# Conditioned sequence trunk with S5, gated linear attention and feed-forward layers

A Trainium2 kernel in Tile, and a series of changes to it. Each change is traced through the code, then its result is given.

The kernel keeps the residual stream of 512 tokens by 1024 channels as eight SBUF tiles `xT`, and computes normalisation, S5 scans, gated chunk recurrences and feed-forward products on them. Large products split each fp32 operand into a high and a low part, and `proj` sums three TensorE products per block in a PSUM bank. The conditioning vector is multiplied with `ada_w`: `ada_first` does the first scale and shift in two halves, part on VectorE and part on TensorE, and `ada_run` does the rest in steps between other work. Temporary tiles share slots by tag, with the counts in `SLOTS`, and PSUM tiles come from the pools `pm` and `pa`. Data dependencies come from the tracked accesses; `tc.issue_after` and the chain in `tact` add queue order only.

## The inputs

The reference program's inputs, by name, type and shape:

~~~text
x: float32 [1, 512, 1024]
c: float32 [1, 1024]
ada_w: float32 [2, 1024, 6144]
ada_b: float32 [2, 6144]
norm_mix_g: float32 [2, 1024]
norm_ffn_g: float32 [2, 1024]
ev_w_in: float32 [1, 1024, 2560]
ev_w_out: float32 [1, 1024, 1024]
s5_lam_re: float32 [1, 32, 64]
s5_lam_im: float32 [1, 32, 64]
s5_b_re: float32 [1, 32, 64, 16]
s5_b_im: float32 [1, 32, 64, 16]
s5_c_re: float32 [1, 32, 16, 64]
s5_c_im: float32 [1, 32, 16, 64]
s5_d: float32 [1, 512]
s5_log_step: float32 [1, 32]
s5_w_glu: float32 [1, 512, 512]
s5_b_glu: float32 [1, 512]
hg_lb_logits: float32 [3, 512]
hg_norm_g: float32 [1, 128]
od_w_in: float32 [1, 1024, 3072]
od_w_a1: float32 [1, 1024, 16]
od_w_a2: float32 [1, 16, 512]
od_b_a: float32 [1, 512]
gla_norm_g: float32 [1, 256]
od_w_out: float32 [1, 1024, 1024]
ffn_w1: float32 [2, 1024, 2816]
ffn_w3: float32 [2, 1024, 2816]
ffn_w2: float32 [2, 2816, 1024]
final_norm_g: float32 [1024]
~~~

## The kernel

This version passes the check below. Parts that the changes do not touch are left out, as marked.

~~~python
import math
from contextlib import ExitStack, nullcontext
import concourse.bass as bass
import concourse.tile as tile
from concourse import mybir
from concourse._compat import with_exitstack
F32 = mybir.dt.float32
F32R = mybir.dt.float32r
U32 = mybir.dt.uint32
U8 = mybir.dt.uint8
I32 = mybir.dt.int32
AF = mybir.ActivationFunctionType
ALU = mybir.AluOpType
AX = mybir.AxisListType
P = 128
D = 1024
T = 512
KT = D // P
NB = T // P
HID = 2816
S5W = 512
EPS = 1e-6
SLOTS = {"n": 4, "X": 4, "sc": 2, "r": 8, "s": 16, "t": 13}
TABLES = {
    AF.Silu: "silu_and_others", AF.Sin: "silu_and_others", AF.Sigmoid: "sigmoid_and_others",
    AF.Exp: "natural_log_exp_and_others", AF.Ln: "natural_log_exp_and_others",
    AF.Gelu_apprx_tanh: "gelu_apprx_tanh_and_others", AF.Sqrt: "sqrt_and_others",
}
TH = (slice(0, T // 2), slice(T // 2, T))
LEVELS = (1, 2, 4, 8, 16, 32, 64)
MAGIC = 12582912.0
TWO_PI = 6.2831850051879883
# ... lines 33 to 36 left out
def trunk(
    ctx: ExitStack,
    tc: tile.TileContext,
    x, c, ada_w, ada_b, norm_mix_g, norm_ffn_g, ev_w_in, ev_w_out,
    s5_lam_re, s5_lam_im, s5_b_re, s5_b_im, s5_c_re, s5_c_im, s5_d, s5_log_step,
    s5_w_glu, s5_b_glu, hg_lb_logits, hg_norm_g, od_w_in, od_w_a1, od_w_a2, od_b_a,
    gla_norm_g, od_w_out, ffn_w1, ffn_w3, ffn_w2, final_norm_g,
    cst, lmask, out,
):
    nc = tc.nc
    x = x[0]
    out = out[0]
    cp = ctx.enter_context(tc.tile_pool(name="cp", bufs=1))
    wp = ctx.enter_context(tc.tile_pool(name="wp", bufs=3))
    xp = ctx.enter_context(tc.tile_pool(name="xp", bufs=1))
    hp = ctx.enter_context(tc.tile_pool(name="hp", bufs=2))
    tp = ctx.enter_context(tc.tile_pool(name="tp", bufs=1))
    ap = ctx.enter_context(tc.tile_pool(name="ap", bufs=2))
    sp = ctx.enter_context(tc.tile_pool(name="sp", bufs=4))
    pm = ctx.enter_context(tc.tile_pool(name="pm", bufs=4, space=bass.MemoryType.PSUM))
    pa = ctx.enter_context(tc.tile_pool(name="pa", bufs=2, space=bass.MemoryType.PSUM))
    def tt(name, tag, shape=(P, T), dtype=F32):
        return tp.tile(list(shape), dtype, tag=tag, name=name, bufs=SLOTS[tag])
    def sm(name, shape, dtype=F32, bufs=4):
        return sp.tile(list(shape), dtype, name=name, tag=name, bufs=bufs)
    def const(name, shape, dtype=F32):
        return cp.tile(list(shape), dtype, name=name, tag=name)
    def mm_ps(name, shape=(P, T)):
        return pm.tile(list(shape), F32, tag="mm", name=name)
    def ps_a(name, shape=(P, T)):
        return pa.tile(list(shape), F32, tag="a", name=name)
    def ps_b(name, shape=(P, T)):
        return pa.tile(list(shape), F32, tag="b", name=name)
    V, A, G, PE = nc.vector, nc.scalar, nc.gpsimd, nc.tensor
    def act(o, i, f, **kw):
        return A.activation(out=o, in_=i, func=f, **kw)
    table = {"set": None, "last": None}
    order = mybir.DependencyInfo(mybir.DependencyClass.NoSync, mybir.DependencyReason.DATA)
    def tact(o, i, f, **kw):
        def queue(new):
            if table["last"] is not None:
                tc.add_manual_dep(new.ins, table["last"].ins.name, order, reason="table sets in order")
            table["last"] = new
        if table["set"] != TABLES[f]:
            table["set"] = TABLES[f]
            queue(A.preload_act_table_set(TABLES[f]))
        ins = act(o, i, f, **kw)
        queue(ins)
        return ins
    def ttv(e, o, a, b, op):
        e.tensor_tensor(out=o, in0=a, in1=b, op=op)
    def tsv(e, o, a, s1, op0, s2=None, op1=None):
        if s2 is None:
            e.tensor_scalar(out=o, in0=a, scalar1=s1, scalar2=None, op0=op0)
        else:
            e.tensor_scalar(out=o, in0=a, scalar1=s1, scalar2=s2, op0=op0, op1=op1)
    def stt(o, a, s, b, op0, op1):
        V.scalar_tensor_tensor(out=o, in0=a, scalar=s, in1=b, op0=op0, op1=op1)
# ... lines 95 to 100 left out
    xin = hp.tile([P, NB, D], F32, tag="h", name="xin", bufs=2)
# ... lines 102 to 145 left out
    def ada_loads():
        for l, pieces in later:
            n = 2 * len(pieces)
            r = P // n
            src = ada_w[l].rearrange("(k z r) n -> k r z n", z=2, r=r)
            for k in range(4 * n):
                wr = wp.tile([P, 2, T], F32, tag="ar", name=f"ar{l}{pieces[0]}{k}", bufs=2)
                for g in range(n):
                    c0 = pieces[g // 2] * D + g % 2 * T
                    nc.sync.dma_start(out=wr[g * r : g * r + r], in_=src[k, :, :, c0 : c0 + T])
                for j in range(2):
                    yield wr[:, j, :]
    def ada_run():
        loads = ada_loads()
        nxt = [next(loads) for _ in range(2)]
        for l, pieces in later:
            n = 2 * len(pieces)
            acc = ap.tile([P, T], F32, tag="acc", name=f"acc{l}{pieces[0]}", bufs=1)
# ... lines 164 to 178 left out
            for j, i in enumerate(pieces):
                c0 = i * 8
                ttv(V, mod[:, l, c0 : c0 + 8], fp[:, j * 8 : j * 8 + 8], cols1[:, l * 48 + c0 : l * 48 + c0 + 8], ALU.add)
                if i in (1, 4):
                    g0 = 96 + (i // 4) * 16 + l * 8
                    stt(gsc[:, l * 2 + i // 4, :], mod[:, l, c0 : c0 + 8], 1.0, cols1[:, g0 : g0 + 8], ALU.add, ALU.mult)
                done.add((l, i))
            yield
# ... lines 187 to 189 left out
    def ada_steps():
        n, upto = pace
        for _ in range(n):
            if len(done) < 2 + upto:
                next(ada, None)
    def ada_need(*ps):
        while not done.issuperset(ps):
            next(ada)
    pace = [0, 0]
    xT = [xp.tile([P, T], F32, name=f"x{m}", tag=f"x{m}") for m in range(KT)]
    def wraw(src, nk, name, cols=P):
        raw = wp.tile([P, nk, cols], F32, tag="raw", name=f"raw_{name}", bufs=3)
        nc.sync.dma_start(out=raw, in_=src.rearrange("(k p) n -> p k n", p=P))
        return raw
    def wsplit(raw, nk, name, cols=P, e=nc.vector):
        hi = wp.tile([P, nk, cols], F32R, tag="whi", name=f"whi_{name}", bufs=3)
        act(hi, raw, AF.Copy)
        lo = wp.tile([P, nk, cols], F32R, tag="wlo", name=f"wlo_{name}", bufs=3)
        ttv(e, lo, raw, hi.bitcast(F32), ALU.subtract)
        return hi, lo
    def wload(src, nk, name, cols=P):
        w = wsplit(wraw(src, nk, name, cols), nk, name, cols)
        ada_steps()
        return w
    def split(e, src, name, th, tl):
        hi = tt(f"hi_{name}", th, dtype=F32R)
        lo = tt(f"lo_{name}", tl, dtype=F32R)
        act(hi, src, AF.Copy)
        ttv(e, lo, src, hi.bitcast(F32), ALU.subtract)
        return hi, lo
    def blocks(w, cols=slice(0, P)):
        return [tuple(z[:, k, cols] for z in w) for k in range(w[0].shape[1])]
    def proj(ps, ws, acts, ts=slice(0, T), ks=None):
        n = len(ws)
        for i, ((hi, lo), (ah, al)) in enumerate(zip(ws, acts, strict=True)):
            if ks and i not in ks:
                continue
            PE.matmul(ps, lhsT=hi, rhs=ah[:, ts], start=(i == 0), stop=False)
            PE.matmul(ps, lhsT=hi, rhs=al[:, ts], start=False, stop=False)
            ins = PE.matmul(ps, lhsT=lo, rhs=ah[:, ts], start=False, stop=(i == n - 1))
        return ins
    def proj_halves(todo, acts):
        for ts in TH:
            for ps, ws in todo:
                proj(ps[:, ts], ws, acts, ts)
    def proj_tok(src, acts, name):
        half = KT // 2
        ws = [wload(src[i * half * P : (i + 1) * half * P, :], half, f"{name}{i}", 2 * P) for i in range(2)]
        res = []
        for b0 in range(0, NB, 2):
            ps = mm_ps(f"{name}{b0}", (P, 2, 2 * P))
            for i in range(2):
                o = ps[:, i, :]
                s = slice((b0 + i) * P, (b0 + i + 1) * P)
                for k in range(KT):
                    ah, al = acts[k]
                    hi, lo = (z[:, k % half, :] for z in ws[k // half])
                    PE.matmul(o, lhsT=ah[:, s], rhs=hi, start=(k == 0), stop=False)
                    PE.matmul(o, lhsT=ah[:, s], rhs=lo, start=False, stop=False)
                    PE.matmul(o, lhsT=al[:, s], rhs=hi, start=False, stop=(k == KT - 1))
# ... lines 250 to 252 left out
    G.memset(eps, EPS)
    def inv_rms(name, ss, n, table=True):
        rs, t, v = (sm(f"{name}{i}", ss.shape) for i in ("rs", "nt", "nv"))
        if table:
# ... lines 257 to 268 left out
    def norm_stats(name, z):
        ts, nb, pst, tag = TH[z], NB // 2, (ps_a, ps_b)[z], "nX"[z]
        sums = tt(f"na_{name}", tag, (P, 2, T // 2))
        for m in range(KT):
            sq = sums[:, m] if m < 2 else tt(f"nsq_{name}{m}", tag, (P, T // 2))
            act(sq, xT[m][:, ts], AF.Square)
            if 1 < m < KT - 1:
                i = int(m not in (2, 4))
                ttv(V if i and not z else G, sums[:, i], sums[:, i], sq, ALU.add)
        parts = [sums[:, 0], sums[:, 1], sq]
        ps = pst(f"nst_{name}", (P, nb + 1, P))
        rb, st = ps[:, 0:nb, :], ps[:, nb, 0:nb]
        for i, q in enumerate(parts):
            for b in range(nb):
                PE.matmul(st, lhsT=q[:, b * P : (b + 1) * P], rhs=eb[:, b, 0:nb],
                          start=(i == 0 and b == 0), stop=(i == len(parts) - 1 and b == nb - 1))
        rs = inv_rms("n", st, D)
        dg = tt(f"ndg_{name}", tag, (P, nb, P))
        for b in range(nb):
            tsv(V, dg[:, b, :], ident, rs[:, b : b + 1], ALU.mult)
            PE.matmul(rb[:, b, :], lhsT=ones, rhs=dg[:, b, :], start=True, stop=True)
        return rb.rearrange("p b t -> p (b t)")
    def norm_parts(name):
        hh = hp.tile([P, KT, T], F32R, tag="h", name=f"hhi_{name}", bufs=2)
        hl = hp.tile([P, KT, T], F32R, tag="h", name=f"hlo_{name}", bufs=2)
        return [(hh[:, m, :], hl[:, m, :]) for m in range(KT)]
    def norm_out(xn, parts, q, l, base, m):
        hh, hl = parts[m]
        gain, shift = gsc[:, q, m : m + 1], mod[:, l, base + m : base + m + 1]
        act(hh, xn, AF.Identity, scale=gain, bias=shift)
        t = tt(f"ht{l}{m}", "t")
        stt(t, xn, gain, hh.bitcast(F32), ALU.mult, ALU.subtract)
        return V.tensor_scalar(out=hl, in0=t, scalar1=shift, scalar2=None, op0=ALU.add)
    def norm_mod(q, l, base, name, parts, z):
        ada_need((l, base // 8), (l, base // 8 + 1))
        rb = norm_stats(f"{name}{z}", z)
        ts = TH[z]
        for m in range(KT):
            hh, hl = (i[:, ts] for i in parts[m])
            shift = mod[:, l, base + m : base + m + 1]
            hf = tt(f"hf_{name}{z}{m}", "nX"[z], (P, T // 2))
            stt(hf, rb, gsc[:, q, m : m + 1], xT[m][:, ts], ALU.mult, ALU.mult)
            act(hh, hf, AF.Identity, bias=shift)
            stt(hl, hf, shift, hh.bitcast(F32), ALU.add, ALU.subtract)
    def ada_first_loads(half):
        tags = iter("s" * 15 + "n")
        ws = []
        for k in range(KT):
            for i in (1, 0):
                w = tt(f"ar0{i}{half}{k}", next(tags))
                nc.sync.dma_start(out=w, in_=ada_w[0, k * P : (k + 1) * P, i * D + half * T : i * D + half * T + T])
                ws.append(w)
        return ws
    def after(ins):
        return tc.issue_after(ins.ins) if ins is not None else nullcontext()
    def ada_first(half, ws, rows=(), n=KT):
        acc = tt(f"acc01{half}", "sc")
        acs = tt(f"acc00{half}", "X") if n < KT else None
        fp = ps_a(f"row{half}")
        row = fp[0:1, :]
        last = None
        for k in range(KT):
            c_ = cond[:, k : k + 1]
            if k == 0:
                tsv(V, acc, ws[0], c_, ALU.mult)
            else:
                stt(acc, ws[2 * k], c_, acc, ALU.mult, ALU.add)
            if k < n:
                ins = PE.matmul(row, lhsT=c_, rhs=ws[2 * k + 1], start=(k == 0), stop=(k == n - 1))
            elif k == n:
                tsv(V, acs, ws[2 * k + 1], c_, ALU.mult)
            else:
                stt(acs, ws[2 * k + 1], c_, acs, ALU.mult, ALU.add)
            if k + 1 in rows:
                last = rows[k + 1](ins)
        rsb = tt(f"rsb{half}", "sc")[0:1, :]
        act(rsb, row, AF.Copy)
        with after(last):
            for m in range(4):
                PE.matmul(fp[:, m : m + 1], lhsT=acc[:, m * P : (m + 1) * P], rhs=ones[:, 0:1], start=True, stop=True)
            for m in range(4):
                o = fp[:, 4 + m : 5 + m]
                ins = PE.matmul(o, lhsT=rsb[:, m * P : (m + 1) * P], rhs=ones[0:1, 0:1], start=True, stop=acs is None)
                if acs is not None:
                    ins = PE.matmul(o, lhsT=acs[:, m * P : (m + 1) * P], rhs=ones[:, 0:1], start=False, stop=True)
        for i in range(2):
            c0 = i * 8 + half * 4
            ttv(V, mod[:, 0, c0 : c0 + 4], fp[:, 4 - 4 * i : 8 - 4 * i], cols1[:, c0 : c0 + 4], ALU.add)
        V.scalar_tensor_tensor(
            out=gsc[:, 0, half * 4 : half * 4 + 4], in0=mod[:, 0, 8 + half * 4 : 12 + half * 4], scalar=1.0,
            in1=cols1[:, 96 + half * 4 : 100 + half * 4], op0=ALU.add, op1=ALU.mult)
        return ins
    def residual(ps, m, l, i, ts=slice(0, T)):
        ada_need((l, i))
        gate = mod[:, l, 8 * i + m : 8 * i + m + 1]
        stt(xT[m][:, ts], ps, gate, xT[m][:, ts], ALU.mult, ALU.add)
    msk = const("msk", [P, len(LEVELS) * 64], U8)
    cidx = tt("cidx", "X", (P, P))
    nc.scalar.dma_start(out=cidx, in_=cst[:, P + 2 : 2 * P + 2])
    mrow = tt("mrow", "X", (P, len(LEVELS) * 64))
    nc.scalar.dma_start(out=mrow, in_=lmask)
    V.tensor_copy(out=msk, in_=mrow)
    def core(os, name, Q, K, F, vw, dv, tag, pst, nw):
        sc = tt(f"sc_{name}", "sc", (P, NB, P))
        ps = pst(f"dgp_{name}", (P, NB, P))
        for w in range(NB):
            s = slice(w * P, (w + 1) * P)
            PE.matmul(ps[:, w, :], lhsT=K[:, s], rhs=Q[:, s], start=True, stop=True)
        e0 = tt(f"e0_{name}", tag)
        ttv(V, e0, Q, F, ALU.mult)
        ttv(V, sc, ps, ident.unsqueeze(1).to_broadcast([P, NB, P]), ALU.mult)
        tots = tt(f"tot_{name}", "X")
        tot, t0 = F, 0
        for li, b in enumerate(LEVELS):
            n = T // (2 * b)
            qv, kv = (z.rearrange("p (n b) -> p n b", b=2 * b) for z in (e0, K))
            ps = pst(f"lv_{name}{b}", (P, NB, 64))
            nb = 64 // b
            nk = P - b
            for w in range(NB):
                PE.matmul(
                    ps[0:nk, w, :].rearrange("p (n b) -> p n b", b=b),
                    lhsT=K[:, w * P : w * P + nk],
                    rhs=qv[:, w * nb : (w + 1) * nb, b:], start=True, stop=True,
                )
            t2 = tot.rearrange("p (n i) -> p n i", i=2)
            ttv(V, kv[:, :, :b], kv[:, :, :b], t2[:, :, 1:2].to_broadcast([P, n, b]), ALU.mult)
            ttv(V, qv[:, :, b:], qv[:, :, b:], t2[:, :, 0:1].to_broadcast([P, n, b]), ALU.mult)
            tot = tots[:, t0 : t0 + n]
            t0 += n
            ttv(V, tot, t2[:, :, 0], t2[:, :, 1], ALU.mult)
            if b >= 32:
                for i in range(0, n // NB):
                    k0 = 2 * b * i
                    act(sc[k0 : k0 + b, :, k0 + b : k0 + 2 * b], ps[k0 : k0 + b, :, i * b : i * b + b], AF.Copy)
            else:
                V.copy_predicated(
                    out=sc[0:nk].rearrange("p w (n b) -> p (w n) b", b=2 * b)[:, :, b:],
                    mask=msk[0:nk, li * 64 : (li + 1) * 64].unsqueeze(1).to_broadcast([nk, NB, 64])
                    .rearrange("p w (n b) -> p w n b", b=b),
                    data=ps[0:nk].rearrange("p w (n b) -> p (w n) b", b=b),
                )
            yield
        el, kh = tot, K.rearrange("p (w t) -> p w t", t=P)
# ... lines 413 to 415 left out
        kt = tt(f"kT_{name}", "X", (P, 3, P))
        act(kt, ps, AF.Copy)
        st = [None]
        for w in range(3):
            ps = pst(f"st_{name}{w}", (P, dv))
            PE.matmul(ps, lhsT=kt[:, w, :], rhs=vw(w), start=True, stop=True)
            if w * dv % (2 * P) == 0:
                S2 = sm("S", [P, 2 * P])
            S = S2[:, w * dv % (2 * P) :][:, 0:dv]
            if w == 0:
                V.tensor_copy(out=S, in_=ps)
            else:
                stt(S, st[w], el[:, w : w + 1], ps, ALU.mult, ALU.add)
            st.append(S)
        yield
        for w0 in range(0, NB, nw):
            po = pst(f"o_{name}{w0}", (P, nw, dv))
            for w in range(w0, w0 + nw):
# ... lines 434 to 438 left out
    def in_step(*runs):
        runs = list(runs)
        while runs:
            runs = [r for r in runs if next(r, runs) is not runs]
    def head_out(name, os, gate, dv, rtag, pst, table):
        res = [tuple(tt(f"{i}_y_{name}{v}", rtag, dtype=F32R) for i in ("hi", "lo")) for v in range(dv // P)]
        def run():
            for po, ws in os:
                n = len(ws)
                ts = slice(ws[0] * P, (ws[-1] + 1) * P)
                ss = sm("ss", [P, n])
                y = tt(f"y_{name}{ws[0]}", "X", (P, n, dv))
                for i in range(n):
                    act(y[:, i, :], po[:, i, :], AF.Square, accum_out=ss[:, i : i + 1])
                rs = inv_rms("h", ss, dv, table)
                for i, w in enumerate(ws):
                    stt(y[:, i, :], po[:, i, :], rs[:, i : i + 1], gate(w), ALU.mult, ALU.mult)
                for v, (hi, lo) in enumerate(res):
                    ps = pst(f"yT_{name}{v}{ws[0]}", (P, n * P))
                    for i in range(n):
                        PE.transpose(ps[:, i * P : (i + 1) * P], y[:, i, v * P : (v + 1) * P], ident)
                    act(hi[:, ts], ps, AF.Copy)
                    ttv(V, lo[:, ts], ps, hi[:, ts].bitcast(F32), ALU.subtract)
                yield
# ... lines 463 to 480 left out
    def s5_params():
        A_, B_ = prow[:, 2, :], prow[:, 3, :]
# ... lines 483 to 546 left out
        L = const("s5L", [P, 2, 16, 5])
# ... lines 548 to 560 left out
    def s5_in_out_loads():
        bn = wp.tile([P, 2, 16, 16], F32, tag="ar", name="bn", bufs=2)
        cn = wp.tile([P, 2, 4, 2, 64], F32, tag="ar", name="cn", bufs=2)
        for i, src in enumerate((s5_b_re, s5_b_im)):
            nc.sync.dma_start(out=bn[:, i], in_=src[0].rearrange("(j g) p h -> (g p) j h", g=2))
        for i, src in enumerate((s5_c_re, s5_c_im)):
            for g in range(2):
                nc.sync.dma_start(out=cn[:, i, :, g, :], in_=src[0].rearrange("(q g) h p -> (g h) q p", g=8))
        return [bn[:, i] for i in range(2)], cn
    def s5_in_out(prm, bn, cn):
        cr, ci = prm[1:3]
        crb, cib = (z.unsqueeze(2).to_broadcast([P, 16, 16]) for z in (cr, ci))
        bb = []
        for i in range(2):
            u = const(f"s5b{i}", [P, 16, 16])
            v = tt(f"bv{i}", "s", (P, 16, 16))
            ttv(G, u, bn[i], crb, ALU.mult)
            ttv(G, v, bn[1 - i], cib, ALU.mult)
            ttv(G, u, u, v, ALU.add if i else ALU.subtract)
            bb.append(u)
        Cc = const("s5c", [P, 2, 16, 16])
        for i in range(2):
            z = cn[:, i]
            ps = ps_b(f"cps{i}", (P, 4, 4, 2, 16))
            for q in range(4):
                PE.transpose(ps[:, q].rearrange("p j g h -> p (j g h)"), z[:, q].rearrange("p g s -> p (g s)"), ident)
            ps = ps.rearrange("p q j g h -> p (q j) g h")
            for g, hs in enumerate(halves):
                act(Cc[hs, i], ps[hs, :, g, :], AF.Copy, scale=1.0 - 2.0 * i)
        return bb, Cc
    zeros = {}
    def zeroed(name):
        if name not in zeros:
            zeros[name] = tt(f"{name}z", "s", (P, 4, 4, 32))
            G.memset(zeros[name], 0.0)
        return zeros[name]
    def s5_mats(q):
        L, pc = prm[0], prm[6]
        bb, Cc = bc
        js = slice(q * 4, q * 4 + 4)
        def cmul(xr, xi, k0, neg, name):
            sh = [P, 4, 4, 16]
            xr, xi = (z.unsqueeze(2).to_broadcast(sh) for z in (xr, xi))
            lr, li = (L[:, z, js, k0 : k0 + 4].unsqueeze(3).to_broadcast(sh) for z in (0, 1))
            t = [tt(f"{name}{q}{z}", "s", (P, 2, 4, 4, 16)) for z in "ab"]
            ttv(G, t[0][:, 0], xr, lr, ALU.mult)
            ttv(G, t[0][:, 1], xi, li, ALU.mult)
            ttv(G, t[0][:, 0], t[0][:, 0], t[0][:, 1], ALU.add if neg else ALU.subtract)
            ttv(G, t[1][:, 0], xi, lr, ALU.mult)
            ttv(G, t[1][:, 1], xr, li, ALU.mult)
            ttv(G, t[1][:, 0], t[1][:, 0], t[1][:, 1], ALU.subtract if neg else ALU.add)
            dst = [zeroed(f"{name}d{i}") for i in range(2)]
            for i in range(2):
                for g, hs in enumerate(halves):
                    act(dst[i][hs, :, :, g * 16 : g * 16 + 16], t[i][hs, 0], AF.Copy)
            return [z.rearrange("p j k c -> p j (k c)") for z in dst]
        B = cmul(bb[0][:, js, :], bb[1][:, js, :], 0, False, "B")
        W = cmul(Cc[:, 0, js, :], Cc[:, 1, js, :], 1, True, "W")
        mp = ps_b(f"M{q}", (P, 4, 16))
        for j in range(4):
            for i in range(2):
                PE.matmul(mp[:, j, :], lhsT=B[i][:, j, :], rhs=Cc[:, i, q * 4 + j, :], start=(i == 0), stop=(i == 1))
        mv = sm("s5M", [P, 4, 2, 16], bufs=1)
        ttv(V, mv, mp.unsqueeze(2).to_broadcast([P, 4, 2, 16]),
            gpar.unsqueeze(1).unsqueeze(3).to_broadcast([P, 4, 2, 16]), ALU.mult)
        mv = mv.rearrange("p j g h -> p j (g h)")
        Km = zeroed("K")
        dk = sm("dk", [32, 4, 32], bufs=1)
        ttv(V, dk, ident[0:32, 0:32].unsqueeze(1).to_broadcast([32, 4, 32]),
            pc[0:32, 64 + q * 4 : 68 + q * 4].unsqueeze(2).to_broadcast([32, 4, 32]), ALU.mult)
        ttv(V, dk, mv[0:32], dk, ALU.add)
        for k in range(4):
            for s in range(4 - k):
                r = 3 - s
                act(Km[32 * r : 32 * r + 32, :, s + k, :], dk if k == 0 else mv[32 * k : 32 * k + 32], AF.Copy)
        Wn = []
        for i in range(2):
            ps = ps_b(f"wnp{q}{i}", (P, 4, P))
            for j in range(4):
                PE.transpose(ps[:, j, :], B[i][:, j, :], ident)
            w = tt(f"wn{q}{i}", "s", (P, 4, P))
            act(w, ps, AF.Copy)
            Wn.append(w)
        return Km, Wn, W
    def s5_tables(q):
        fh, fl = prm[4:6]
        js = slice(q * 4, q * 4 + 4)
        shp = [P, 4, P]
        cb = cidx.unsqueeze(1).to_broadcast(shp)
        ph = tt(f"ph{q}", "r", shp)
        cosT = tt(f"cos{q}", "r", shp)
        ttv(G, ph, fh[:, js].unsqueeze(2).to_broadcast(shp), cb, ALU.mult)
        tsv(V, cosT, ph, MAGIC, ALU.add, MAGIC, ALU.subtract)
        ttv(G, ph, ph, cosT, ALU.subtract)
        ttv(G, cosT, fl[:, js].unsqueeze(2).to_broadcast(shp), cb, ALU.mult)
        ttv(G, ph, ph, cosT, ALU.add)
        tsv(V, ph, ph, 0.5, ALU.min, -0.5, ALU.max)
        act(cosT, ph, AF.Abs)
        tact(cosT, cosT, AF.Sin, scale=-TWO_PI, bias=hpic)
        tact(ph, ph, AF.Sin, scale=TWO_PI)
        return cosT, ph
    def s5_block(q, uT, mats, rot):
        rho = prm[3]
        Km, Wn, (Wr, Wi) = mats
        cosT, sinT = rot
        shp = [P, 4, P]
        U = tt(f"U{q}", "X" if q < 3 else "s", (P, 4, P))
        for j in range(4):
            for s in range(4):
                r = 3 - s
                act(U[32 * r : 32 * r + 32, j, :], uT[32 * j : 32 * j + 32, s:T:4], AF.Copy)
        vps = []
        for i in range(2):
            ps = ps_b(f"vps{q}{i}", (P, 4, P))
            for j in range(4):
                PE.matmul(ps[:, j, :], lhsT=Wn[i][:, j, :], rhs=U[:, j, :], start=True, stop=True)
            vps.append(ps)
        t = [tt(f"rz{q}{z}", "s", shp) for z in "abcd"]
        ttv(V, t[0], vps[0], cosT, ALU.mult)
        ttv(V, t[1], vps[1], sinT, ALU.mult)
        ttv(V, t[2], vps[1], cosT, ALU.mult)
        ttv(V, t[3], vps[0], sinT, ALU.mult)
        ttv(V, t[0], t[0], t[1], ALU.add)
        ttv(G, t[2], t[2], t[3], ALU.subtract)
        z = [t[1], t[3]]
        for i in range(2):
            for j in range(4):
                V.tensor_tensor_scan(
                    out=z[i][:, j, :], data0=rho[:, q * 4 + j : q * 4 + j + 1].to_broadcast([P, P]),
                    data1=t[2 * i][:, j, :], initial=0.0, op0=ALU.mult, op1=ALU.add)
        ttv(V, t[0], z[0], cosT, ALU.mult)
        ttv(G, t[2], z[1], sinT, ALU.mult)
        ttv(V, t[0], t[0], t[2], ALU.subtract)
        ttv(V, z[0], z[0], sinT, ALU.mult)
        ttv(G, z[1], z[1], cosT, ALU.mult)
        ttv(V, z[0], z[0], z[1], ALU.add)
        yp = ps_b(f"yp{q}", (P, 4, P))
        for j in range(4):
            PE.matmul(yp[:, j, :], lhsT=Km[:, j].rearrange("p t c -> p (t c)"), rhs=U[:, j, :], start=True, stop=False)
            PE.matmul(yp[:, j, 1:], lhsT=Wr[:, j, :], rhs=t[0][:, j, 0 : P - 1], start=False, stop=False)
            PE.matmul(yp[:, j, 1:], lhsT=Wi[:, j, :], rhs=z[0][:, j, 0 : P - 1], start=False, stop=True)
        yf = tt(f"yf{q}", "r")
        for j in range(4):
            for s in range(4):
                act(yf[32 * j : 32 * j + 32, s:T:4], yp[32 * s : 32 * s + 32, j, :], AF.Copy)
        return yf
    def s5_glu(yf):
        wg = []
        for i in range(2):
            w = wsplit(wraw(s5_w_glu[0, i * 2 * P : (i + 1) * 2 * P, :], 2, f"wg{i}", T), 2, f"wg{i}", T, V)
            wg += [tuple(z[:, k, :] for z in w) for k in range(2)]
        yr = [split(V, y, f"yr{k}", "s", "s") for k, y in enumerate(yf)]
        res = []
        for m in range(4):
            ps = mm_ps(f"glu{m}")
            proj(ps, [tuple(z[:, m * P : (m + 1) * P] for z in w) for w in wg], yr)
            y = tt(f"ys{m}", "s")
            tact(y, ps, AF.Sigmoid, bias=cols2[:, 12 + m : 13 + m])
            ttv(G, y, y, yf[m], ALU.mult)
            res.append(split(V, y, f"ys{m}", "s", "s"))
        return res
    def ffn(l, h, then):
        w1, w3, w2 = ffn_w1[l], ffn_w3[l], ffn_w2[l]
        nh = HID // P
        t0 = 0
        for part, n in enumerate((12, 10)):
            gs = []
            for t in range(t0, t0 + n):
                pace[:] = 2 * int(part > 0 or t > 1), 10
                cs_ = slice(t * P, (t + 1) * P)
                ups = []
                for i, w in ((1, w1), (3, w3)):
                    w = wload(w[:, cs_], KT, f"f{i}_{l}{t}")
                    ups.append(((mm_ps if t else (ps_a, ps_b)[i // 3])(f"f{i}_{l}{t}"), blocks(w)))
                    if t:
                        proj(*ups[-1], h)
                if not t:
                    proj_halves(ups, h)
                (pa_, _), (pb_, _) = ups
                g = tt(f"g{l}{t}", "n")
                tact(g, pa_, AF.Silu)
                ttv(V, g, g, pb_, ALU.mult)
                gs.append(split(V, g, f"g{l}{t}", "s", "t"))
            rows = slice(t0 * P, (t0 + n) * P)
            nm = KT - 2 * part
# ... lines 746 to 757 left out
        for k in range(0, n, 2):
            r0 = (t0 - n + k) * P
            raw = wp.tile([P, 2, 2 * P], F32, tag="raw", name=f"raw_d{l}{k}", bufs=3)
# ... lines 761 to 770 left out
    def out_first(w, ys, l):
        n = len(ys)
        for m in range(KT):
            ws = wload(w[0 : n * P, m * P : (m + 1) * P], n, f"o{l}{m}")
            ps = mm_ps(f"op{l}{m}")
            proj(ps, blocks(ws), ys)
            residual(ps, m, l, 2)
    def out_rest(w, ys, l, then):
        n = len(ys)
        ws = []
        for k in range(n):
            raw = wp.tile([P, D], F32, tag="raw", name=f"raw_or{l}{k}", bufs=3)
            nc.sync.dma_start(out=raw, in_=w[D - (n - k) * P : D - (n - k - 1) * P, :])
            ws.append([split(V, raw[:, i * T : (i + 1) * T], f"or{l}{k}{i}", "s", "s") for i in range(D // T)])
        for z, ts in enumerate(TH):
            for m in range(0, KT, 2):
                ps = mm_ps(f"or{l}{m}{z}", (P, 2, T // 2))
                for j in (m, m + 1):
                    c = slice(j * P % T, j * P % T + P)
                    proj(ps[:, j - m], [tuple(q[:, c] for q in ws[k][j * P // T]) for k in range(n)], ys, ts)
                for j in (m, m + 1):
                    residual(ps[:, j - m], j, l, 2, ts)
            then(KT - 1, z)
    def then_norm(q, l, base, name, res):
        res += norm_parts(name)
        def then(m, z):
            if m == KT - 1 and z is not None:
                norm_mod(q, l, base, name, res, z)
        return then
    with tc.high_priority(offset=-3000):
        prm = s5_params()
    lb, oml = lbs[0]
    win = ev_w_in[0]
    aw = [ada_first_loads(0)]
    us = [win[:, q * P : (q + 1) * P] for q in range(4)]
    raw = [wraw(us[q], KT, f"u{q}") for q in range(2)]
    aw.append(ada_first_loads(1))
    raw.append(wraw(us[2], KT, "u2"))
    crow = tt("crow", "n", (32, 2, P))
    crow = {n: crow[0 : 8 * n, n // 4, :].rearrange("k (g p) -> k g p", g=n) for n in (2, 4)}
    for n in (2, 4):
        for g in range(n):
            nc.sync.dma_start(out=crow[n][:, g, :], in_=c.rearrange("o (k p) -> (o k) p", p=P // n))
    bcl = s5_in_out_loads()
    ada_first(0, aw[0])
    hold = G.tensor_copy(out=sm("hold", [P, 4]), in_=gsc[:, 0, 0:4])
    xn = hp.tile([P, NB, D], F32, tag="h", name="xn", bufs=2)
    xss = sm("xss", [P, NB])
    for b in range(NB):
        act(xn[:, b, :], xtok[b], AF.Square, accum_out=xss[:, b : b + 1])
    xrs = inv_rms("x", xss, D, False)
    for m in range(KT):
        ps = mm_ps(f"xps{m}")
        for b in range(NB):
            PE.transpose(ps[:, b * P : (b + 1) * P], xtok[b][:, m * P : (m + 1) * P], ident)
        act(xT[m], ps, AF.Copy)
    for b in range(NB):
        if b % 2:
            act(xn[:, b, :], xtok[b], AF.Copy, scale=xrs[:, b : b + 1])
        else:
            tsv(V, xn[:, b, :], xtok[b], xrs[:, b : b + 1], ALU.mult)
    h = norm_parts("m0")
    xns = []
    for m in range(KT):
        ps = (mm_ps if m < 4 else ps_b)(f"xnps{m}")
        for b in range(NB):
            PE.transpose(ps[:, b * P : (b + 1) * P], xn[:, b, m * P : (m + 1) * P], ident)
        if m < 4:
            hl = norm_out(ps, h, 0, 0, 0, m)
        else:
            xns.append(tt(f"xnT{m}", "t"))
            act(xns[-1], ps, AF.Copy)
    ups = [mm_ps(f"u{q}") for q in range(4)]
    wu = [blocks(wsplit(raw[q], KT, f"u{q}")) for q in range(2)]
    second = range(4, KT)
    def u_part(q, ks):
        def run(ins):
            with after(ins):
                return proj(ups[q], wu[q], h, ks=ks)
        return run
    with after(hl):
        fold1 = ada_first(1, aw[1], {4: u_part(0, range(4))}, 4)
    raw.append(wraw(us[3], KT, "u3"))
    with after(hl):
        wu.append(blocks(wsplit(raw[2], KT, "u2")))
    for q in range(1, 3):
        u_part(q, range(4))(None)
    for m in second:
        norm_out(xns[m - 4], h, 0, 0, 0, m)
    wu.append([])
    for i in range(2):
        w = split(V, raw[3][:, 4 * i : 4 * i + 4, :].rearrange("p k n -> p (k n)"), f"u3{i}", "t", "t")
        wu[3] += blocks([z.rearrange("p (k n) -> p k n", n=P) for z in w])
    u_part(3, range(4))(fold1)
    tps = ps_b("tps")
    for n in (2, 4):
        PE.transpose(tps[:, 8 * n : 16 * n], crow[n].rearrange("k g p -> k (g p)"), ident[0 : 8 * n, 0 : 8 * n])
        tact(conds[n], tps[:, 8 * n : 16 * n], AF.Silu)
    with after(hold):
        bc = s5_in_out(prm, *bcl)
    for q in range(4):
        proj(ups[q], wu[q], h, ks=second)
    with after(hold):
        mats = [s5_mats(0)]
    with after(G.tensor_copy(out=sm("hold", [P, 4]), in_=gsc[:, 0, 4:8])):
        rot = [s5_tables(q) for q in range(4)]
    ng = const("ng", [P, 2 * P])
    hng = ng[:, 0:P]
    nc.scalar.dma_start(out=hng, in_=hg_norm_g.partition_broadcast(P).rearrange("p o n -> p (o n)"))
    def tok_tiles(src, name, f, tag):
        os = [tt(f"{name}{i}s", tag, (P, 2, 2 * P)) for i in range(2)]
        f(os, proj_tok(src, h, name))
        return os
    def keep(os, pss):
        for o, ps in zip(os, pss):
            act(o, ps, AF.Copy)
    def hg_gate(os, pss):
        for o, ps in zip(os, pss):
            tact(o, ps, AF.Sigmoid)
            ttv(V, o, o, ps, ALU.mult)
            o4 = o.rearrange("p w (g n) -> p (w g) n", g=2)
            ttv(G, o4, o4, hng.unsqueeze(1).to_broadcast([P, 4, P]), ALU.mult)
    def hg_fq(hd):
        c0 = S5W + hd * P
        hi, lo = wload(win[:, c0 : c0 + P], KT, f"hq{hd}")
        psq = mm_ps(f"hq{hd}")
        proj(psq, blocks((hi, lo)), h)
        c0 = S5W + 512 + hd * P
        hi, lo = wload(win[:, c0 : c0 + P], KT, f"hf{hd}")
        ps = (ps_a if hd < 2 else mm_ps)(f"hf{hd}")
        proj(ps, blocks((hi, lo)), h)
        Q = tt(f"hq{hd}", "t")
        K = tt(f"hk{hd}", "t")
        lg = tt(f"lg{hd}", "t")
        tact(Q, psq, AF.Sigmoid)
        tact(lg, ps, AF.Sigmoid)
        tact(K, ps, AF.Sigmoid, scale=-1.0)
        ttv(V, Q, Q, psq, ALU.mult)
        act(K, K, AF.Copy, scale=oml[:, hd : hd + 1])
        act(lg, lg, AF.Identity, scale=oml[:, hd : hd + 1], bias=lb[:, hd : hd + 1])
        return Q, K, lg
    def hg_v(pr):
        c0 = S5W + 2 * 512 + pr * 2 * P
        return tok_tiles(win[:, c0 : c0 + 2 * P], f"hv{pr}", keep, "t")
    def hg_g(pr):
        c0 = S5W + 3 * 512 + pr * 2 * P
        return tok_tiles(win[:, c0 : c0 + 2 * P], f"hg{pr}", hg_gate, "n")
    def hg_core(hd, os, fq, vt, pst):
        cs_ = slice((hd % 2) * P, (hd % 2 + 1) * P)
        return core(os, f"h{hd}", *fq, lambda w: vt[w // 2][:, w % 2, cs_], P, "t", pst, 4 if hd < 2 else 2)
    def hg_out(hd, os, gt, pst):
        cs_ = slice((hd % 2) * P, (hd % 2 + 1) * P)
        return head_out(f"h{hd}", os, lambda w: gt[w // 2][:, w % 2, cs_], P, "r", pst, hd > 1)
    def hg_outs(*runs):
        in_step(*(r for _, r in runs))
        return sum((res for res, _ in runs), [])
    yfs = []
    heads = []
    def s5_next():
        q = len(yfs)
        yfs.append(s5_block(q, ups[q], mats[q], rot[q]))
        if q < 3:
            mats.append(s5_mats(q + 1))
    def gelu():
        for y in yfs:
            tact(y, y, AF.Gelu_apprx_tanh)
    os = [[] for _ in range(4)]
    pace[:] = 3, 3
    s5_next()
    fq0 = hg_fq(0)
    s5_next()
    v0 = hg_v(0)
    fq1 = hg_fq(1)
    s5_next()
    g0 = hg_g(0)
# ... lines 946 to 953 left out
    g1 = hg_g(1)
    ys = s5_glu(yfs)
    in_step(hg_core(2, os[2], fq2, v1, ps_a), hg_core(3, os[3], fq3, v1, ps_b))
    heads += hg_outs(hg_out(2, os[2], g1, ps_a), hg_out(3, os[3], g1, ps_b))
# ... lines 958 to 960 left out
    a1r = const("a1r", [P, KT, 32], F32R)
    act(a1r[:, :, 0:16], a1, AF.Copy)
    ttv(V, a1r[:, :, 16:32], a1, a1r[:, :, 0:16].bitcast(F32), ALU.subtract)
    a2 = tt("a2", "n", (96, 512))
    for i in range(6):
# ... lines 966 to 975 left out
    def gla_qk(hd, i):
        c0 = 512 * i + hd * P
        w = wload(win[:, c0 : c0 + P], KT, f"g{'qk'[i]}{hd}")
        return (mm_ps if hd or i else ps_b)(f"g{'qk'[i]}{hd}"), blocks(w)
# ... lines 980 to 993 left out
    def gla_gate(os, pss):
        for o, ps in zip(os, pss):
            tact(o, ps, AF.Silu)
            ttv(G, o, o, gng.unsqueeze(1).to_broadcast([P, 2, 2 * P]), ALU.mult)
    heads = []
    for hd in range(4):
# ... lines 1000 to 1011 left out
        Q, K = (tt(f"g{i}{hd}", tag) for i in "qk")
# ... lines 1013 to 1033 left out
    def finish(m, z):
        if "x" not in fin:
            fin["x"] = hp.tile([P, NB, D], F32, tag="h", name="xfin", bufs=2)
# ... lines 1037 to 1053 left out
        for i, b in enumerate(bs):
            ob = wp.tile([P, D], F32, tag=("raw", "ar")[z], name=f"ob{b}", bufs=3 - z)
# ... lines 1056 to 1068 left out
_INS = ['x', 'c', 'ada_w', 'ada_b', 'norm_mix_g', 'norm_ffn_g', 'ev_w_in', 'ev_w_out',
# ... lines 1070 to 1072 left out
def _constants():
    import numpy as np
    p = np.arange(P)
    cst = np.zeros((P, 2 * P + 2), np.float32)
    cst[:, 0:P] = np.eye(P)
    cst[:, P] = (p // 16) % 2 == 0
    cst[:, P + 1] = (p // 16) % 2 == 1
    cst[:, P + 2 :] = p[None, :]
    cols = np.arange(64)
    lm = [((p[:, None] // (2 * b) == cols[None, :] // b) & (p[:, None] % (2 * b) < b)) for b in LEVELS]
    return cst, np.concatenate(lm, axis=1).astype(np.float32)
def kernel(**inputs):
# ... lines 1085 to 1092 left out
    for name, a in named:
        arrays[f"in_{name}_dram"] = a
        args.append(nc.dram_tensor(f"in_{name}_dram", a.shape, mybir.dt.from_np(a.dtype), kind="ExternalInput").ap())
    args.append(nc.dram_tensor("out_dram", (1, T, D), F32, kind="ExternalOutput").ap())
# ... lines 1097 to 1101 left out
~~~

## The check

Each version is built for the chip and then run in the instruction-level simulator with its race detector on. The run must end, and the outputs must be finite and agree with the reference within bounds. A version can fail by a data race (a PSUM bank conflict among them), a semaphore race, a deadlock, NaN or inf, wrong values, a read of memory that it has not written, or a refusal by the build. The simulator fills memory that was never written with NaN and refuses most reads of bytes that still belong to an earlier tile. Tile gives a tile its slot at its first write; tiles of one tag take their slots in the order in which the code first writes them, while other ready work may be reordered; a deadlock over slots is found when the kernel is built.

## Change 1, to the kernel above

~~~diff
--- before.py
+++ after.py
@@ -298,7 +298,7 @@
         act(hh, xn, AF.Identity, scale=gain, bias=shift)
         t = tt(f"ht{l}{m}", "t")
         stt(t, xn, gain, hh.bitcast(F32), ALU.mult, ALU.subtract)
-        return V.tensor_scalar(out=hl, in0=t, scalar1=shift, scalar2=None, op0=ALU.add)
+        tsv(V, hl, t, shift, ALU.add)
     def norm_mod(q, l, base, name, parts, z):
         ada_need((l, base // 8), (l, base // 8 + 1))
         rb = norm_stats(f"{name}{z}", z)
@@ -354,10 +354,10 @@
         for i in range(2):
             c0 = i * 8 + half * 4
             ttv(V, mod[:, 0, c0 : c0 + 4], fp[:, 4 - 4 * i : 8 - 4 * i], cols1[:, c0 : c0 + 4], ALU.add)
-        V.scalar_tensor_tensor(
+        gsc_ = V.scalar_tensor_tensor(
             out=gsc[:, 0, half * 4 : half * 4 + 4], in0=mod[:, 0, 8 + half * 4 : 12 + half * 4], scalar=1.0,
             in1=cols1[:, 96 + half * 4 : 100 + half * 4], op0=ALU.add, op1=ALU.mult)
-        return ins
+        return ins, gsc_
     def residual(ps, m, l, i, ts=slice(0, T)):
         ada_need((l, i))
         gate = mod[:, l, 8 * i + m : 8 * i + m + 1]
@@ -397,10 +397,8 @@
             tot = tots[:, t0 : t0 + n]
             t0 += n
             ttv(V, tot, t2[:, :, 0], t2[:, :, 1], ALU.mult)
-            if b >= 32:
-                for i in range(0, n // NB):
-                    k0 = 2 * b * i
-                    act(sc[k0 : k0 + b, :, k0 + b : k0 + 2 * b], ps[k0 : k0 + b, :, i * b : i * b + b], AF.Copy)
+            if b == 64:
+                act(sc[0:64, :, 64:], ps[0:64], AF.Copy)
             else:
                 V.copy_predicated(
                     out=sc[0:nk].rearrange("p w (n b) -> p (w n) b", b=2 * b)[:, :, b:],
@@ -668,7 +666,7 @@
         for j in range(4):
             for s in range(4):
                 r = 3 - s
-                act(U[32 * r : 32 * r + 32, j, :], uT[32 * j : 32 * j + 32, s:T:4], AF.Copy)
+                V.tensor_copy(out=U[32 * r : 32 * r + 32, j, :], in_=uT[32 * j : 32 * j + 32, s:T:4])
         vps = []
         for i in range(2):
             ps = ps_b(f"vps{q}{i}", (P, 4, P))
@@ -812,8 +810,7 @@
         for g in range(n):
             nc.sync.dma_start(out=crow[n][:, g, :], in_=c.rearrange("o (k p) -> (o k) p", p=P // n))
     bcl = s5_in_out_loads()
-    ada_first(0, aw[0])
-    hold = G.tensor_copy(out=sm("hold", [P, 4]), in_=gsc[:, 0, 0:4])
+    _, gsc0 = ada_first(0, aw[0])
     xn = hp.tile([P, NB, D], F32, tag="h", name="xn", bufs=2)
     xss = sm("xss", [P, NB])
     for b in range(NB):
@@ -836,23 +833,24 @@
         for b in range(NB):
             PE.transpose(ps[:, b * P : (b + 1) * P], xn[:, b, m * P : (m + 1) * P], ident)
         if m < 4:
-            hl = norm_out(ps, h, 0, 0, 0, m)
+            norm_out(ps, h, 0, 0, 0, m)
         else:
             xns.append(tt(f"xnT{m}", "t"))
             act(xns[-1], ps, AF.Copy)
     ups = [mm_ps(f"u{q}") for q in range(4)]
-    wu = [blocks(wsplit(raw[q], KT, f"u{q}")) for q in range(2)]
+    wu = [blocks(wsplit(raw[0], KT, "u0", e=G))]
+    with after(gsc0):
+        wu.append(blocks(wsplit(raw[1], KT, "u1", e=G)))
     second = range(4, KT)
     def u_part(q, ks):
         def run(ins):
             with after(ins):
                 return proj(ups[q], wu[q], h, ks=ks)
         return run
-    with after(hl):
-        fold1 = ada_first(1, aw[1], {4: u_part(0, range(4))}, 4)
+    with after(gsc0):
+        fold1, _ = ada_first(1, aw[1], {4: u_part(0, range(4))}, 4)
     raw.append(wraw(us[3], KT, "u3"))
-    with after(hl):
-        wu.append(blocks(wsplit(raw[2], KT, "u2")))
+    wu.append(blocks(wsplit(raw[2], KT, "u2")))
     for q in range(1, 3):
         u_part(q, range(4))(None)
     for m in second:
@@ -866,14 +864,10 @@
     for n in (2, 4):
         PE.transpose(tps[:, 8 * n : 16 * n], crow[n].rearrange("k g p -> k (g p)"), ident[0 : 8 * n, 0 : 8 * n])
         tact(conds[n], tps[:, 8 * n : 16 * n], AF.Silu)
-    with after(hold):
-        bc = s5_in_out(prm, *bcl)
+    bc = s5_in_out(prm, *bcl)
     for q in range(4):
         proj(ups[q], wu[q], h, ks=second)
-    with after(hold):
-        mats = [s5_mats(0)]
-    with after(G.tensor_copy(out=sm("hold", [P, 4]), in_=gsc[:, 0, 4:8])):
-        rot = [s5_tables(q) for q in range(4)]
+    rot = [s5_tables(q) for q in range(4)]
     ng = const("ng", [P, 2 * P])
     hng = ng[:, 0:P]
     nc.scalar.dma_start(out=hng, in_=hg_norm_g.partition_broadcast(P).rearrange("p o n -> p (o n)"))
@@ -906,8 +900,8 @@
         tact(lg, ps, AF.Sigmoid)
         tact(K, ps, AF.Sigmoid, scale=-1.0)
         ttv(V, Q, Q, psq, ALU.mult)
-        act(K, K, AF.Copy, scale=oml[:, hd : hd + 1])
-        act(lg, lg, AF.Identity, scale=oml[:, hd : hd + 1], bias=lb[:, hd : hd + 1])
+        tsv(V, K, K, oml[:, hd : hd + 1], ALU.mult)
+        tsv(V, lg, lg, oml[:, hd : hd + 1], ALU.mult, lb[:, hd : hd + 1], ALU.add)
         return Q, K, lg
     def hg_v(pr):
         c0 = S5W + 2 * 512 + pr * 2 * P
@@ -926,6 +920,7 @@
         return sum((res for res, _ in runs), [])
     yfs = []
     heads = []
+    mats = [s5_mats(0)]
     def s5_next():
         q = len(yfs)
         yfs.append(s5_block(q, ups[q], mats[q], rot[q]))
~~~

The change moves several ScalarE copies and scalings to VectorE, sends level 32 of `core` through `copy_predicated`, replaces the `hold` and `hl` ordering with `gsc0`, and traces `s5_mats(0)` later. Two things are to be checked: whether `msk` at level 32 selects exactly the blocks of `sc` that the removed copies wrote, and whether the new order of first writes lets every tile of tag "s" get a slot.

At `b = 32` the loop has `li = 5`, `n = 8` and `nk = 96`. The removed copies wrote `sc[0:32, :, 32:64]` from `ps` columns 0 to 31 and `sc[64:96, :, 96:128]` from columns 32 to 63. The mask needs `p // 64 == cols // 32` and `p % 64 < 32`, which holds for exactly those rows and columns and for no row from 32 to 63. The matmuls fill all 96 rows by 64 columns, so the data is written. At `b = 64`, `n // NB` is 1, and the single `act` covers that one block.

Between the old and new places of `s5_mats(0)` stand `s5_tables`, whose tiles have tag "r", then `ng` and function definitions. First writes of "s" therefore keep their order: `prow`, 15 of `aw[0]`, 15 of `aw[1]`, `bv0`, `bv1`, then `s5_mats(0)`. The second `ada_first` frees `aw[1]` without reading any later "s" tile. Five zeroed tiles, two `wn`, four `rz` and `U3` make 12 of 16 slots.

`gsc0` is a VectorE instruction traced before both `after(gsc0)` blocks, so its edges close no circle.

Verdict: it passes the check.

Result: the version passed the check.

## Change 2, on top of change 1

~~~diff
--- before.py
+++ after.py
@@ -348,9 +348,7 @@
                 PE.matmul(fp[:, m : m + 1], lhsT=acc[:, m * P : (m + 1) * P], rhs=ones[:, 0:1], start=True, stop=True)
             for m in range(4):
                 o = fp[:, 4 + m : 5 + m]
-                ins = PE.matmul(o, lhsT=rsb[:, m * P : (m + 1) * P], rhs=ones[0:1, 0:1], start=True, stop=acs is None)
-                if acs is not None:
-                    ins = PE.matmul(o, lhsT=acs[:, m * P : (m + 1) * P], rhs=ones[:, 0:1], start=False, stop=True)
+                ins = PE.matmul(o, lhsT=rsb[:, m * P : (m + 1) * P], rhs=ones[0:1, 0:1], start=True, stop=True)
         for i in range(2):
             c0 = i * 8 + half * 4
             ttv(V, mod[:, 0, c0 : c0 + 4], fp[:, 4 - 4 * i : 8 - 4 * i], cols1[:, c0 : c0 + 4], ALU.add)
~~~

The change removes the matmul in `ada_first` that adds the `acs` product to `fp[:, 4:8]`, and closes each `rsb` matmul with `stop=True`. Two things are to be checked: whether `fp[:, 4:8]` still receives all `KT` terms in every call of `ada_first`, and whether each `rsb` matmul with `start=True` leaves the finished columns of `fp` intact.

`ada_first(0, aw[0])` takes `n=KT`, so `acs` is `None` and `row` receives eight matmuls, k from 0 to 7. The second call passes `n` as 4. There `if k < n` sends only k = 0 to 3 to `row`; at k = 4 `tsv(V, acs, ws[2 * k + 1], c_, ALU.mult)` starts `acs`, and k = 5 to 7 are added to it. `rsb` copies `row`, and the removed matmul was the only path from `acs` to `fp`. In the second call `fp[:, 4:8]` holds four of eight terms.

Each `rsb` matmul writes one column of one bank with `start=True`. By the Trainium skill's page "PSUM — Partial Sum Buffer", such a matmul clears written-bits over the bank and leaves data outside its output. No finished column is accumulated into again, so the columns stay intact.

With `half` 1 and `i` 0, the short sum goes into `mod[:, 0, 4:8]`. `norm_out` takes it as `shift` for m = 4 to 7, so channels 512 to 1023 of `h` lack the product with rows 512 to 1023 of `ada_w`, and every projection of `h` is finite but wrong.

Verdict: it gives wrong values.

Result: the version gave wrong values.

~~~text
output 0 (1, 512, 1024): relative error 1.552e-01 (under 2e-2 is asked for); farthest at (0, 241, 536): 1.4391769170761108 for -14.472686767578125
~~~

## Change 3, to the kernel above

~~~diff
--- before.py
+++ after.py
@@ -348,9 +348,7 @@
                 PE.matmul(fp[:, m : m + 1], lhsT=acc[:, m * P : (m + 1) * P], rhs=ones[:, 0:1], start=True, stop=True)
             for m in range(4):
                 o = fp[:, 4 + m : 5 + m]
-                ins = PE.matmul(o, lhsT=rsb[:, m * P : (m + 1) * P], rhs=ones[0:1, 0:1], start=True, stop=acs is None)
-                if acs is not None:
-                    ins = PE.matmul(o, lhsT=acs[:, m * P : (m + 1) * P], rhs=ones[:, 0:1], start=False, stop=True)
+                ins = PE.matmul(o, lhsT=rsb[:, m * P : (m + 1) * P], rhs=ones[0:1, 0:1], start=True, stop=True)
         for i in range(2):
             c0 = i * 8 + half * 4
             ttv(V, mod[:, 0, c0 : c0 + 4], fp[:, 4 - 4 * i : 8 - 4 * i], cols1[:, c0 : c0 + 4], ALU.add)
~~~

The change makes the `rsb` matmul in `ada_first` the only folding matmul that writes each column of `fp[:, 4:8]`, dropping the following matmul on `acs`. Two things are to be checked: whether closing each column with `start=True, stop=True` keeps the other columns of `fp` intact, and whether `rsb` alone carries the sum over all `KT` row blocks in both calls of `ada_first`.

All eight folded columns lie in `fp`, one PSUM tile of 512 fp32, which is one bank. Each `rsb` matmul writes its own column `4 + m`, after the four `acc` matmuls wrote columns 0 to 3. The Trainium skill's page "PSUM — Partial Sum Buffer" says that a group's first matmul clears written-bits of the bank, not data. Every column now gets just one folding matmul, so no later addition depends on a cleared bit, and the other columns survive.

`rsb` is a copy of `row`, and `row` takes a matmul only under `if k < n`. In `ada_first(0, aw[0])`, `n` is 8 and all eight row blocks are in it. The call `ada_first(1, aw[1], {4: u_part(0, range(4))}, 4)` puts k = 0 to 3 in `row` and k = 4 to 7 in `acs`. Nothing now carries `acs` into `fp`.

For `half` 1 the columns `fp[:, 4:8]` become `mod[:, 0, 4:8]`, the shift of m = 4 to 7. The products with rows 512 to 1023 of `ada_w[0]` are missing from it, `norm_out` adds this shift to both parts of `h`, and the output values are wrong.

Verdict: it gives wrong values.

Result: the version gave wrong values.

~~~text
output 0 (1, 512, 1024): relative error 1.552e-01 (under 2e-2 is asked for); farthest at (0, 241, 536): 1.4391632080078125 for -14.472686767578125
~~~

## Change 4, to the kernel above

~~~diff
--- before.py
+++ after.py
@@ -348,9 +348,7 @@
                 PE.matmul(fp[:, m : m + 1], lhsT=acc[:, m * P : (m + 1) * P], rhs=ones[:, 0:1], start=True, stop=True)
             for m in range(4):
                 o = fp[:, 4 + m : 5 + m]
-                ins = PE.matmul(o, lhsT=rsb[:, m * P : (m + 1) * P], rhs=ones[0:1, 0:1], start=True, stop=acs is None)
-                if acs is not None:
-                    ins = PE.matmul(o, lhsT=acs[:, m * P : (m + 1) * P], rhs=ones[:, 0:1], start=False, stop=True)
+                ins = PE.matmul(o, lhsT=rsb[:, m * P : (m + 1) * P], rhs=ones[0:1, 0:1], start=True, stop=True)
         for i in range(2):
             c0 = i * 8 + half * 4
             ttv(V, mod[:, 0, c0 : c0 + 4], fp[:, 4 - 4 * i : 8 - 4 * i], cols1[:, c0 : c0 + 4], ALU.add)
@@ -843,25 +841,25 @@
     ups = [mm_ps(f"u{q}") for q in range(4)]
     wu = [blocks(wsplit(raw[q], KT, f"u{q}")) for q in range(2)]
     second = range(4, KT)
-    def u_part(q, ks):
+    with after(hl):
+        wu.append(blocks(wsplit(raw[2], KT, "u2")))
+    def u_parts(*qs):
         def run(ins):
-            with after(ins):
-                return proj(ups[q], wu[q], h, ks=ks)
+            for q in qs:
+                with after(ins):
+                    ins = proj(ups[q], wu[q], h, ks=range(4))
+            return ins
         return run
     with after(hl):
-        fold1 = ada_first(1, aw[1], {4: u_part(0, range(4))}, 4)
+        fold1 = ada_first(1, aw[1], {4: u_parts(0, 1), 8: u_parts(2)})
     raw.append(wraw(us[3], KT, "u3"))
-    with after(hl):
-        wu.append(blocks(wsplit(raw[2], KT, "u2")))
-    for q in range(1, 3):
-        u_part(q, range(4))(None)
     for m in second:
         norm_out(xns[m - 4], h, 0, 0, 0, m)
     wu.append([])
     for i in range(2):
         w = split(V, raw[3][:, 4 * i : 4 * i + 4, :].rearrange("p k n -> p (k n)"), f"u3{i}", "t", "t")
         wu[3] += blocks([z.rearrange("p (k n) -> p k n", n=P) for z in w])
-    u_part(3, range(4))(fold1)
+    u_parts(3)(fold1)
     tps = ps_b("tps")
     for n in (2, 4):
         PE.transpose(tps[:, 8 * n : 16 * n], crow[n].rearrange("k g p -> k (g p)"), ident[0 : 8 * n, 0 : 8 * n])
~~~

The change drops the `acs` matmul, calls the second `ada_first` with the default `n`, splits `u2` earlier, and issues the first halves of `u0` to `u2` inside that call through `u_parts`. Two things are to be checked: whether `row` holds all `KT` products when `rsb` copies it, and whether the `after` edges chained through `u_parts` form an order that the PE queue and the weight slots can satisfy.

The second call is now `ada_first(1, aw[1], {4: u_parts(0, 1), 8: u_parts(2)})`, so `n` is 8 in both calls and `acs` is `None`. The removed branch has nothing to add. `row` gets matmuls for k = 0 to 7, `start` at 0 and `stop` at 7, all traced before `act(rsb, row, AF.Copy)`, which depends on them. The `u0` and `u1` matmuls traced between them and the `u2` matmuls after them write tiles of pool `pm`, each a full bank, so their `start=True` clears no bit of `fp`. `row` is complete.

The edges run from `u0` to row k = 3, from `u1` to `u0`, from `u2` to row k = 7, from the folding matmuls to `u2`, and from `u3` to the last folding matmul. Each points from a later traced PE instruction to an earlier one. These projections use `ks=range(4)`, so of `h` they need only `h[0]` to `h[3]`, which need nothing from this call. The splits of `u0`, `u1` and `u2` are traced before it and take the three slots of "whi" and of "wlo"; `u3` uses tag "t". Each first half is issued once, and `proj(ups[q], wu[q], h, ks=second)` completes it.

Verdict: it passes the check.

Result: the version passed the check.
